# A change to a kernel

A Trainium2 kernel in Tile. Each change is traced through the code before it is run; then its result is given, and at the end why.

## The inputs

From the reference program:

~~~python
D_MODEL = 1024
BATCH = 1
SEQ = 256
DEPTH = 2
N_MIXERS = 2
N_CONV_LAYERS = (DEPTH + 1) // 2
N_MLA_LAYERS = DEPTH // 2
N_DENSE_LAYERS = (DEPTH + 1) // 2
N_MOE_LAYERS = DEPTH // 2
CONV_WIDTH = 3
N_HEADS = 8
QK_NOPE_DIM = 128
QK_ROPE_DIM = 64
QK_HEAD_DIM = QK_NOPE_DIM + QK_ROPE_DIM
V_HEAD_DIM = 128
Q_LORA_RANK = 384
KV_LORA_RANK = 256
ROPE_THETA = 10000.0
Q_BLOCK = 128
D_FF_DENSE = 2816
N_EXPERTS = 8
TOP_K = 2
D_FF_EXPERT = 2048
EPS = 1e-6
DEPTH_2 = 1
CHUNK = 64
MEM_LEN = 256
FOX_HEADS = 8
FOX_HEAD_DIM = 64
FOX_WIDTH = FOX_HEADS * FOX_HEAD_DIM
POOL_WIDTH = D_MODEL - FOX_WIDTH
POOL_WINDOWS = (2, 4, 8, 16)
POOL_GROUPS = len(POOL_WINDOWS)
POOL_GROUP_DIM = POOL_WIDTH // POOL_GROUPS
IN_COLS = 3 * FOX_WIDTH + POOL_WIDTH + FOX_HEADS
MEM_HEADS = 4
MEM_HEAD_DIM = 128
MEM_WIDTH = MEM_HEADS * MEM_HEAD_DIM
D_FF = ((-(-8 * D_MODEL // 3) + 255) // 256) * 256
_drawn_inputs = setup_inputs
def setup_inputs(seed=0):
    out = dict(first_inputs(seed))
    for name, value in second_inputs(seed + 1).items():
        if name != "x":
            out[name + "_2"] = value
    return out
def setup_inputs(seed=0):
    import zlib
    import numpy as np
    out = dict(_drawn_inputs(seed))
    spreads = {}
    factors = {'mla_q_a_norm': 8.0,
     'mla_kv_a_norm': 6.504,
     'mla_q_norm': 8.0,
     'mla_k_norm': 7.701,
     'g_q_fox_2': 6.218,
     'g_k_fox_2': 8.0,
     'g_mem_q_2': 8.0,
     'g_mem_kv_2': 8.0,
     'g_q_mem_2': 8.0,
     'g_k_mem_2': 8.0,
     'g_ffn_2': 8.0}
    for name, (base, spread) in spreads.items():
        noise = np.random.default_rng([zlib.crc32(name.encode()), seed]).standard_normal(out[name].shape)
        drawn = base * np.exp(spread * noise) if base else spread * noise
        out[name] = __import__('jax').numpy.asarray(drawn.astype(out[name].dtype))
    for name, factor in factors.items():
        out[name] = (out[name] * factor).astype(out[name].dtype)
    return out
~~~

## The kernel

This version passes the check below. Parts that the changes do not touch are left out, as marked.

~~~python
import math
from contextlib import ExitStack
import numpy as np
import concourse.bass as bass
import concourse.tile as tile
from concourse import mybir
from concourse.masks import make_identity
from concourse._compat import with_exitstack
F32 = mybir.dt.float32
F32R = mybir.dt.float32r
BF16 = mybir.dt.bfloat16
I32 = mybir.dt.int32
# ... lines 13 to 16 left out
PSUM = bass.MemoryType.PSUM
P = 128
D = 1024
S = 256
NT = S // P
KD = D // P
EPS = 1e-6
FF = 2816
NF = FF // P
NEG = -1e30
NH = 8
NOPE = 128
ROPE = 64
QK = NOPE + ROPE
QL = 384
KVL = 256
NE = 8
FE = 2048
CAP = 128
FH = 8
FD = 64
FW = 512
MH = 4
MD = 128
INV_FREQ = (10000.0 ** (-np.arange(0, ROPE, 2) / ROPE)).astype(np.float32)
TWO_PI = 2 * math.pi
C1 = 6.28125
C2 = float(np.float32(TWO_PI - C1))
C3 = float(np.float32(TWO_PI - C1 - C2))
# ... lines 46 to 57 stand in the diff
FFN_TAIL = ("f1 zp000 f2 zp010 zp001 zp011 zr00 zs00 f2 zp100 zr01 zs01 zp101 f2 zn0 zr10 f2 zp110 f1 zs10 zp111 "
    "zr11 zt zs11 zn1")
MLA_ORDER = ("b00 B a00 f2 w f2 p a10 a01 b01 c0 f2 f1 a11 f2 b10 c1 L0 b11 h0 L1 f2 h1 k00 l0 k01 f2 k10 l1 f2 "
    "k11 q00 f2 q01 n0 f1 r0 q10 q11 u0 f2 k20 R0 K0 Q0 r1 f1 k21 f1 f2 s00 s01 n1 m0 e0 u1 Q1 d00 q20 "
    "d01 K1 R1 q21 n2 r2 f2 s10 y01 f1 s11 f2 y00 m1 e1 u2 Q2 k30 q30 R2 d10 K2 d11 q31 f2 k31 y11 v0 n3 "
    "s21 y10 r3 s20 m2 f2 e2 u3 f1 Q3 d20 v1 d21 o0 f1 N0 K3 R3 s30 s31 f1 y20 f1 m3 e3 f2 o1 d30 d31 f2 "
    "f1 f1 f1 N1 N2 y30 y21 f2 y31 f1 v3 f1 f2 f2 v2 N3 f1 zp010 N4 f1 zp000 zp011 f1 zp001 zr00 zp110 "
    "zp100 zp101 zr01 zp111 zs00 zs01 zn0 zr10 f1 zs10 zr11 zt zs11 zn1")
ROUTE_ORDER = ("k00 f1 n0 w P0 k01 r0 n1 k10 r1 P1 R k11 K O S f2 f1 G0 f1 G1 f1 B f2")
TAIL_ORDER = ("v00 d00 d01 d10 d20 d11 h0 d21 f2 c00 h1 c10 v01 c11 zs10 f1 f2 f2 f2 zs00 zs11 c01 zs01 zn0 f1 zn1 "
    "v10 f2 zt f2 f2 f2 f1 v11 V f2")
FOX_ORDER = ("w b a000 a010 S00 a001 a100 F0 f1 f2 U00 a011 S01 F1 a101 f2 U01 D a111 S11 a110 a201 a200 S10 a210 "
    "f2 U11 U10 f2 C f2 Q0 V0 a211 f2 K0 f1 Q1 s00 f2 f2 f2 s01 m0 V1 f1 f1 e0 d00 g0 g1 K2 x0 y00 d01 f1 "
    "K1 f2 y01 x1 s11 s10 m1 v0 e1 Q2 d10 d11 f2 f1 f1 g3 f1 y10 g2 y11 s20 s21 v1 K3 f1 m2 f2 Q3 e2 d20 "
    "f2 d21 x3 x2 s30 y20 s31 m3 f2 e3 f1 d30 y21 d31 o0 y31 v2 y30 o1 zp010 f1 f2 v3 zp000 f1 zp001 f1 "
    "zr00 zp011 zp100 zr01 zs00 zs01 f2 zp101 f1 f1 f2 zn0 zr10 zp110 zt zp111 zr11 f2 zs10 zs11 zn1 f1")
MEM_ORDER = ("a00 a10 q0 Q0 w a01 f2 f1 a11 q1 s00 m00 s01 m01 e00 Q1 d00 s10 e01 m10 y00 s11 d01 y01 m11 e10 d10 "
    "v0 e11 y10 zp010 zp000 zp001 d11 f2 zr00 y11 f1 v1 zp011 zp100 zp110 zp101 zr01 zs00 zs01 zn0 f2 zt "
    "zr10 zp111 f1 zr11 zs10 f1 zs11 zn1 f2")
FFN2_HEAD = ("f2 f2 a00 a10 f2 f1 f2 w a20 f2 f1 a01 a21 a11 a30 a31 f1 f1 A f2 u04 f1 f2 f1 T f2 f2 u05 f2 f2 f1 "
    "f2 u06 o0 f2 f2 u07 o1 o2")
FFN2_TAIL = ("zp110 f1 f2 zp010 zp000 zp100 zp111 zp101 zp011 zp001 zr01 zr11 zr10 zr00 f1")
class Chunk:
    def __init__(self, src, cols):
        self.src, self.cols = src, cols
        self.raw = self.hi = self.lo = None
        self.first = self.last = None
# ... lines 85 to 92 stand in the diff
                return h[:, k - k0, s], l[:, k - k0, s]
class Body:
    def __init__(self, ctx, tc, t, out):
        self.ctx, self.tc, self.nc, self.t, self.out = ctx, tc, tc.nc, t, out
        ent = ctx.enter_context
        self.const = ent(tc.tile_pool(name="const", bufs=1))
        self.raw = ent(tc.tile_pool(name="raw", bufs=RAW))
        self.wsp = ent(tc.tile_pool(name="wsp", bufs=WSP))
        self.act = ent(tc.tile_pool(name="act", bufs=1))
        self.ps = ent(tc.tile_pool(name="ps", bufs=1, space=PSUM))
        self.n = 0
        self.steps = []
    def chunk(self, src, cols=2048):
        return Chunk(src, cols)
    def add(self, fn, *chunks, rate=None):
        for c in chunks:
            if c.first is None:
# ... lines 110 to 112 left out
    def run(self):
        order = list(dict.fromkeys(c for _, chunks, _ in self.steps for c in chunks))
        at = {c: i for i, c in enumerate(order)}
        self.loaded = done = need = 0
        def piece():
# ... lines 118 to 122 left out
                c.hi = self.wsp.tile([P, c.cols], F32R, tag="wh", name=f"wh{i}")
                c.lo = self.wsp.tile([P, c.cols], F32R, tag="wl", name=f"wl{i}")
            w = c.cols // PIECES
            w = slice(j * w, (j + 1) * w)
            self.split_to(c.hi[:, w], c.lo[:, w], c.raw[:, w])
            return done + 1
        def fill(n):
            nonlocal done
            for _ in range(n):
# ... lines 132 to 153 left out
        c.raw = self.raw.tile([P, c.cols], F32, tag="raw", name=f"raw{self.loaded}")
# ... lines 155 to 158 left out
    def bank(self, tag="b", dt=F32):
        self.n += 1
        return self.ps.tile([P, 512 if dt == F32 else 1024], dt, tag=tag, name=f"ps{self.n}", bufs=BANKS[tag])
    def buf(self, tag, shape, dt=F32):
        self.n += 1
        return self.act.tile(shape, dt, tag=tag, name=f"{tag}_{self.n}", bufs=TAGS.get(tag, 1 if tag.startswith("row") else 2))
    def split(self, src):
        n = src.shape[-1]
        if n == S:
            both = self.buf("w2", [P, 2, S], F32R)
            hi, lo = both[:, 0], both[:, 1]
        else:
            hi, lo = self.buf("w2", [P, n], F32R), self.buf("w2", [P, n], F32R)
        self.split_to(hi, lo, src)
        return hi, lo
    def split_to(self, hi, lo, src):
        self.nc.scalar.copy(hi, src)
        self.nc.vector.tensor_tensor(lo, src, hi.bitcast(F32), ALU.subtract)
    def mm3(self, ps, a, b, start, stop):
        mm = self.nc.tensor.matmul
# ... lines 179 to 184 stand in the diff
        self.nc.sync.dma_start(r, bass.AP(tensor=v.tensor, offset=v.offset + self.t["off"][name], ap=[[0, P], [1, n]]))
        return r
    def rstd(self, tag, ss, n, width):
        nc = self.nc
        v, r = self.buf(tag + "v", [P, n]), self.buf(tag + "r", [P, n])
        nc.vector.tensor_scalar(v, ss, 1.0 / width, EPS, op0=ALU.mult, op1=ALU.add)
        nc.gpsimd.tensor_tensor(r, v, self.mhalf[:, :n], ALU.pow)
        return r
    def setup(self, gain):
        nc, c = self.nc, self.const
        self.x = c.tile([P, NT, D], F32, name="x")
        for t in range(NT):
            nc.sync.dma_start(self.x[:, t], self.t["x"][t * P:(t + 1) * P])
            if t == 0:
                gain()
        self.ident = c.tile([P, P], F32, name="ident")
        make_identity(nc, self.ident)
        self.mhalf = c.tile([P, 16], F32, name="mhalf")
        nc.gpsimd.memset(self.mhalf, -0.5)
        b = self.bank("t")
        for i in range(WARM):
            nc.tensor.transpose(b[:, i % 4 * P:(i % 4 + 1) * P], self.ident, self.ident)
    def constants(self):
# ... lines 208 to 231 left out
        raw = self.buf("w2", [P, 2, KD, 8])
        nc.scalar.dma_start(raw, self.t["narrow"])
        both = c.tile([P, 2, KD, 16], F32R, name="nboth")
        nc.scalar.copy(both[:, :, :, :8], raw)
        nc.vector.tensor_tensor(both[:, :, :, 8:], raw, both[:, :, :, :8].bitcast(F32), ALU.subtract)
        self.router, self.wf = both[:, 0], both[:, 1]
    def rope_tables(self):
# ... lines 239 to 247 left out
        ang = self.buf("w2", [P, NT, R])
        for t in range(NT):
            nc.vector.tensor_scalar(ang[:, t], fr, posf[:, t:t + 1], None, op0=ALU.mult)
        n = self.buf("w2", [P, NT, R])
        ni = self.buf("w2", [P, NT, R], I32)
# ... lines 253 to 258 left out
        w = self.buf("w2", [P, NT, R])
        a2 = self.buf("w2", [P, NT, R])
# ... lines 261 to 273 left out
    def norm(self, gain, tag="n4"):
        return Norm(self, gain, None, None, tag)
    def closing(self, acc, work, nxt, first):
        chunks = list(dict.fromkeys(c for c, _, _ in work))
        def tile_(t, n, half):
            ts = slice(t * P, (t + 1) * P)
            if (t, n) not in acc:
                acc[t, n] = self.bank()
            for i, (c, r, get) in enumerate(work):
                if c is chunks[half]:
                    w = slice(r * D + n * 512, r * D + (n + 1) * 512)
                    h, l = get()
                    self.mm3(acc[t, n], (h[:, ts], l[:, ts]), c[w], first and i == 0, i == len(work) - 1)
# ... lines 287 to 291 left out
        return {"zp": lambda t, n, half: (lambda: tile_(t, n, half), chunks[half]), "zr": lambda t, n: (lambda: add(t, n),),
                **self.entering(nxt)}
    def entering(self, norm):
        return norm and {"zs": lambda t, n: (lambda: norm.stats(t, n),), "zn": lambda t: (lambda: norm.scale(t),),
                         "zt": lambda: (lambda: norm.turn(0),), "w": lambda: (lambda: norm.turn(1),)} or {}
    def project(self, acc, c, r, part, start):
        for t in range(NT):
            ts = slice(t * P, (t + 1) * P)
            for n in range(2):
                if start:
                    acc[t, n] = self.bank()
                w = slice(r * D + n * 512, r * D + (n + 1) * 512)
                self.mm3(acc[t, n], (part[0][:, ts], part[1][:, ts]), c[w], start, False)
    def conv(self, norm, nxt):
        nc, t_ = self.nc, self.t
        cin = [self.chunk(t_["conv_in"][i]) for i in range(12)]
        cout = [self.chunk(t_["conv_out"][i]) for i in range(4)]
# ... lines 309 to 331 stand in the diff
                self.project(acc, cout[d], r, got.pop(2 * d + r), d == 0 and r == 0)
        closing = self.closing(acc, [(cout[j // 2], j % 2, lambda j=j: got[j]) for j in range(4, 8)], nxt, False)
        self.play(CONV_HEAD, self.entering(norm))
        self.play(CONV_ORDER, {
            "x": lambda i, j: (lambda: features(10 * i + j), cin[10 * i + j]), "g": lambda j: (lambda: gated(j),),
            "o": lambda d: (lambda: out(d), cout[d]), "C": lambda: (self.constants,), "T": lambda: (self.rope_tables,), **closing})
    def ffn(self, norm, gu0, gu, down, nxt, orders):
        nc = self.nc
        c0 = [self.chunk(gu0[i]) for i in range(4)]
        cu = [self.chunk(gu[i]) for i in range(NF - 4)]
        cd = [self.chunk(down[i]) for i in range(NF // 2)]
        acc, got, rows = {}, {}, {}
        def row_part(i, t):
            if i % 2 == 0:
                rows[i // 2, t] = self.bank()
            for kk in range(4):
                k = 4 * (i % 2) + kk
                self.mm3(rows[i // 2, t], norm.xT(k, slice(t * P, (t + 1) * P)), c0[i][kk * 512:(kk + 1) * 512],
                         k == 0, k == KD - 1)
        def rows_act():
            hs = []
            for t in range(NT):
                sg, h = self.buf("w2", [P, 512]), self.buf("w2", [P, 512])
                nc.scalar.activation(sg, rows[0, t], AF.Silu)
                nc.vector.tensor_mul(h, sg, rows[1, t])
                hs.append(h)
            rows["h"] = hs
        def rows_turn():
            th, tl = self.buf("n4", [P, 4, S], F32R), self.buf("n4", [P, 4, S], F32R)
            for t in range(NT):
                b = self.bank("t")
                for k in range(4):
                    nc.tensor.transpose(b[:, k * P:(k + 1) * P], rows["h"][t][:, k * P:(k + 1) * P], self.ident)
                ts = slice(t * P, (t + 1) * P)
                self.split_to(th[:, :, ts], tl[:, :, ts], b.rearrange("p (k m) -> p k m", m=P))
# ... lines 367 to 380 stand in the diff
                self.project(acc, cd[d], r, got.pop(2 * d + r), d == 0 and r == 0)
        d = NF // 2 - 2
        step = self.closing(acc, [(cd[j // 2], j % 2, lambda j=j: got[j]) for j in range(2 * d, NF)], nxt, False)
        step.update({
            "a": lambda i, t: (lambda: row_part(i, t), c0[i]), "w": lambda: (lambda: norm.turn(1),),
            "A": lambda: (rows_act,), "T": lambda: (rows_turn,),
            "u": lambda i, j: (lambda: up(10 * i + j), cu[10 * i + j - 4]), "o": lambda d: (lambda: out(d), cd[d])})
        self.play(orders[0], step)
        for j in range(8, NF):
            self.add(lambda j=j: up(j), cu[j - 4])
            if j % 2 == 1 and j < NF - 1:
                d = (j - 3) // 2
                self.add(lambda d=d: out(d), cd[d])
        self.play(orders[1], step)
    def rows(self, acc, xT, c, k0, kn, cols, t, start, stop):
        if start:
            acc[t] = self.bank()
        for kk in range(kn):
            k = k0 + kk
            self.mm3(acc[t][:, :cols], xT(k, slice(t * P, (t + 1) * P)), c[kk * cols:(kk + 1) * cols],
                     start and kk == 0, stop and kk == kn - 1)
    def causal_scores(self, pairs):
        mm = self.nc.tensor.matmul
        b = self.bank()
        for t, o, d in ((0, b[:, :P], b[:, :P]), (1, b[:, P:384], b[:, 256:384])):
            ts = slice(t * P, (t + 1) * P)
            for i, (q, k) in enumerate(pairs):
                mm(o, lhsT=q[:, ts], rhs=k[:, :(t + 1) * P], start=i == 0, stop=False)
            mm(d, lhsT=self.identb, rhs=self.mask, start=False, stop=True)
        return b
    CUT = (0, slice(0, P)), (1, slice(P, 384))
# ... lines 412 to 417 left out
    def causal_exp(self, d, scale):
# ... lines 419 to 424 left out
        d["p"] = [self.buf("w2", [P, 384]) for _ in range(2)]
# ... lines 426 to 437 left out
    def causal_turn(self, d, h):
        nc = self.nc
        p = d["p"][h]
        b = self.bank("t")
        for c in range(3):
            nc.tensor.transpose(b[:, c * P:(c + 1) * P], p[:, c * P:(c + 1) * P], self.ident)
        pT = d["pT", h] = self.buf("w2", [P, 384])
        nc.scalar.copy(pT, b[:, :384])
    def causal_values(self, o, v, pT):
        mm = self.nc.tensor.matmul
        mm(o, lhsT=v[:, 0], rhs=pT[:, :S], start=True, stop=False)
        mm(o[:, P:], lhsT=v[:, 1], rhs=pT[:, S:], start=False, stop=True)
    def mla(self, norm, nxt, other):
# ... lines 451 to 461 left out
        def prepare():
            g["ch"], g["cl"] = self.buf("c6", [P, 5, S], F32R), self.buf("c6", [P, 5, S], F32R)
            g["kr"], g["ssr"] = self.buf("kr", [P, NT, ROPE]), self.buf("ssr", [P, NT])
        def latent(t, b, n, k0, gain):
            ss, dn, hn = self.buf("lss", [P, 1]), self.buf("q", [P, QL]), self.buf("q", [P, QL])
            nc.scalar.activation(self.buf("w2", [P, QL])[:, :n], b[:, :n], AF.Square, accum_out=ss)
# ... lines 468 to 471 left out
        def kv_latent(t):
            b = acckv[t]
            g["tkv", t] = latent(t, b, KVL, 3, g["kva"])
            nc.scalar.activation(self.buf("w2", [P, QL])[:, :ROPE], b[:, KVL:320], AF.Square,
                                 accum_out=g["ssr"][:, t:t + 1])
            kg = self.buf("kg", [P, 1, ROPE])
            nc.vector.tensor_mul(kg[:, 0], b[:, KVL:320], g["k"][:, NOPE:])
            self.rope(g["kr"][:, t:t + 1, None, :], kg[:, :, None, :], slice(t, t + 1), 1)
        def q_latent(t):
            g["tq", t] = latent(t, accq[t], QL, 0, g["qa"])
        def keys(c, t):
            ch, cl = g["ch"], g["cl"]
            if t == 0:
                st[c] = dict(k=self.buf("q", [P, NT, 2, QK]), v=self.buf("w2", [P, NT, 2, MD]),
                             ss=self.buf("pss", [P, 2, NT, 2]))
            k, v, ss = (st[c][n] for n in ("k", "v", "ss"))
            ts = slice(t * P, (t + 1) * P)
            b = self.bank()
            for i in range(2):
                self.mm3(b, (ch[:, 3 + i, ts], cl[:, 3 + i, ts]), ck[c][i * 512:(i + 1) * 512], i == 0, i == 1)
            bv = b.rearrange("p (h c d) -> p h c d", h=2, c=2)
            for h in range(2):
                nc.scalar.activation(self.buf("e1", [P, NOPE]), bv[:, h, 0], AF.Square, accum_out=ss[:, 1, t, h:h + 1])
            nc.scalar.copy(v[:, t], bv[:, :, 1])
            nc.vector.tensor_mul(k[:, t, :, :NOPE], bv[:, :, 0], g["k"][:, None, :NOPE].to_broadcast([P, 2, NOPE]))
        def queries(c, t):
# ... lines 498 to 501 left out
            ts = slice(t * P, (t + 1) * P)
            b = self.bank()
            for i in range(3):
                self.mm3(b[:, :384], (ch[:, i, ts], cl[:, i, ts]), cq[c][i * 384:(i + 1) * 384], i == 0, i == 2)
            bv = b[:, :384].rearrange("p (h d) -> p h d", d=QK)
            for h in range(2):
                nc.scalar.activation(self.buf("e1", [P, QK]), bv[:, h], AF.Square, accum_out=ss[:, 0, t, h:h + 1])
            nc.vector.tensor_mul(q[:, t], bv, g["q"][:, None, :].to_broadcast([P, 2, QK]))
        def norms(c):
            ss = st[c]["ss"]
            nc.vector.tensor_add(ss[:, 1], ss[:, 1], g["ssr"][:, :, None].to_broadcast([P, NT, 2]))
            st[c]["r"] = self.rstd("p", ss.rearrange("p a t h -> p (a t h)"), 8, QK)
        def rotate(c):
            d = st[c]
            qr, kr2 = self.buf("e1", [P, NT, 2, ROPE]), self.buf("e1", [P, NT, 2, ROPE])
            self.rope(qr, d["q"][:, :, :, NOPE:], slice(0, NT), 2)
            d["rope"] = qr, kr2
        def unit(c):
# ... lines 520 to 522 left out
            nc.vector.tensor_mul(d["rope"][1], g["kr"][:, :, None, :].to_broadcast([P, NT, 2, ROPE]),
                                 rk[:, :, :, None].to_broadcast([P, NT, 2, ROPE]))
            nc.vector.tensor_mul(k[:, :, :, :NOPE], k[:, :, :, :NOPE],
                                 rk[:, :, :, None].to_broadcast([P, NT, 2, NOPE]))
            rq = self.buf("prq", [P, 4])
            nc.vector.tensor_scalar(rq, r[:, :4], QK ** -0.5, None, op0=ALU.mult)
            d["rq"] = rq.rearrange("p (t h) -> p t h", h=2)
        def turn(c, w):
            d = st[c]
            b = self.bank("t")
            for i in range(2):
                for t in range(NT):
                    src = d["rope"][i][:, t].rearrange("p h d -> p (h d)") if w == "r" else d[w][:, t, i, :NOPE]
                    nc.tensor.transpose(b[:, i * S + t * P:i * S + (t + 1) * P], src, self.ident)
            o = d[w + "T"] = self.buf("w2", [P, 2, S])
            (nc.vector.tensor_copy if w == "q" else nc.scalar.copy)(o.rearrange("p h s -> p (h s)"), b)
        def scores(c, h):
            d = st[c]
            rs = slice(h * ROPE, (h + 1) * ROPE)
            d["b", h] = self.causal_scores([(d["qT"][:, h], d["kT"][:, h]), (d["rT"][rs, 0], d["rT"][rs, 1])])
# ... lines 543 to 549 stand in the diff
            hs = slice(2 * c, 2 * c + 2)
            self.split_to(g["oh"][:, hs], g["ol"][:, hs], o.rearrange("p (h s) -> p h s", s=S))
        def out(c):
            for r in range(2):
                self.project(acc, co[c], r, (g["oh"][:, 2 * c + r], g["ol"][:, 2 * c + r]), c == 0 and r == 0)
        step = self.closing(acc, [(co[j // 2], j % 2, lambda j=j: (g["oh"][:, j], g["ol"][:, j])) for j in range(4, 8)], nxt,
                            False)
        step.update({
            "a": lambda i, t: (lambda: self.rows(acckv, norm.xT, ca[i], 4 * i, 4, 320, t, i == 0, i == 1), ca[i]),
            "b": lambda i, t: (lambda: self.rows(accq, norm.xT, cb[i], 4 * i, 4, 384, t, i == 0, i == 1), cb[i]),
            "B": lambda: (begin,), "w": lambda: (lambda: norm.turn(1),), "p": lambda: (prepare,),
            "c": lambda t: (lambda: kv_latent(t),), "L": lambda t: (lambda: g["tkv", t](),),
            "h": lambda t: (lambda: q_latent(t),), "l": lambda t: (lambda: g["tq", t](),),
            "k": lambda c, t: (lambda: keys(c, t), ck[c]), "q": lambda c, t: (lambda: queries(c, t), cq[c]),
            "n": lambda c: (lambda: norms(c),), "r": lambda c: (lambda: rotate(c),), "u": lambda c: (lambda: unit(c),),
            "R": lambda c: (lambda: turn(c, "r"),), "Q": lambda c: (lambda: turn(c, "q"),),
            "K": lambda c: (lambda: turn(c, "k"),), "s": lambda c, h: (lambda: scores(c, h),),
# ... lines 567 to 572 left out
    def transposed(self, src, nk, xh, xl, t):
        b = self.bank("t")
        for k in range(nk):
            self.nc.tensor.transpose(b[:, k * P:(k + 1) * P], src[:, k * P:(k + 1) * P], self.ident)
        ts = slice(t * P, (t + 1) * P)
        self.split_to(xh[:, :nk, ts], xl[:, :nk, ts], b[:, :nk * P].rearrange("p (k m) -> p k m", m=P))
    def rope(self, dst, src, ts, nh):
# ... lines 580 to 583 left out
        tmp = self.buf("e1", [P, nt, nh, ROPE])
# ... lines 585 to 588 left out
    def moe(self, norm, nxt, other):
        nc, t_ = self.nc, self.t
        g = {}
        def parts(t):
            if t == 0:
                g["rh"], g["rl"] = self.buf("c6", [P, NT, D], F32R), self.buf("c6", [P, NT, D], F32R)
            self.split_to(g["rh"][:, t], g["rl"][:, t], norm.h[t])
        def narrow(t):
            ts = slice(t * P, (t + 1) * P)
            b = self.bank()
            for k in range(KD):
                xh, xl = norm.xT(k, ts)
                nc.tensor.matmul(b[:, :16], lhsT=xh, rhs=self.router[:, k], start=k == 0, stop=False)
                nc.tensor.matmul(b[:, :8], lhsT=xl, rhs=self.router[:, k, :8], start=False, stop=k == KD - 1)
            return b
        def route(t):
# ... lines 605 to 608 left out
            l2, l, p, m, s = (self.buf("r" + n, [P, NE]) for n in ("l2", "l", "p", "mx", "s"))
            nc.scalar.copy(l2, b[:, 8:16])
# ... lines 611 to 624 left out
        def rank():
            mask = g["mask"]
            b = self.bank()
            mm = nc.tensor.matmul
            mm(b[:, 0:8], lhsT=self.striu, rhs=mask[:, 0], start=True, stop=True)
            mm(b[:, 8:16], lhsT=self.onesb, rhs=mask[:, 0], start=True, stop=False)
            mm(b[:, 8:16], lhsT=self.striu, rhs=mask[:, 1], start=False, stop=True)
            mm(b[:, 16:24], lhsT=self.onesb, rhs=mask[:, 0], start=True, stop=False)
            mm(b[:, 16:24], lhsT=self.onesb, rhs=mask[:, 1], start=False, stop=True)
# ... lines 634 to 641 left out
        def overflow():
            most = nc.values_load(g["cnt"][0:1, 0:1], min_val=0, max_val=S)
            with self.tc.If(most > CAP):
                pos2 = self.buf("rpos2", [P, NT, NE])
                nc.vector.tensor_scalar(pos2, g["pos"], -float(CAP), None, op0=ALU.add)
# ... lines 647 to 649 left out
        step = {
            "n": lambda t: (lambda: g.update({("l", t): narrow(t)}),), "w": lambda: (lambda: norm.turn(1),),
# ... lines 652 to 658 left out
    def fox(self, norm, nxt):
# ... lines 660 to 672 left out
        def forget(t):
            ts = slice(t * P, (t + 1) * P)
            b = self.bank("t")
            for k in range(KD):
                xh, xl = norm.xT(k, ts)
                nc.tensor.matmul(b[:, :16], lhsT=xh, rhs=self.wf[:, k], start=k == 0, stop=False)
                nc.tensor.matmul(b[:, :8], lhsT=xl, rhs=self.wf[:, k, :8], start=False, stop=k == KD - 1)
            f2 = self.buf("f2", [P, FH])
            nc.vector.tensor_add(f2, g["bf"], b[:, 8:16])
            nc.vector.tensor_add(g["f"][:, t], f2, b[:, :8])
# ... lines 683 to 690 left out
        def sums():
            lf = g["lf"]
            b = self.bank("t")
# ... lines 694 to 703 left out
        def proj(i, ci, t):
            self.rows(acs[i], norm.xT, cin[2 * i + ci], 4 * ci, 4, FW, t, ci == 0, ci == 1)
        def square(i, t):
            av = acs[i][t].rearrange("p (h d) -> p h d", d=FD)
            sq, ss = self.buf("w2", [P, FH, FD]), self.buf("fss", [P, FH])
            qg = g["qg", i, t] = self.buf("w2", [P, FH, FD])
# ... lines 710 to 716 left out
        def vals(t):
            if t == 0:
                g["v"] = self.buf("n4", [P, NT, FW])
            nc.scalar.copy(g["v"][:, t], acs[2][t])
        def pooled(q):
            c = cpin[q // 2]
            if q == 0:
                g["zh"], g["zl"] = self.buf("n4", [P, 4, S], F32R), self.buf("n4", [P, 4, S], F32R)
            pb = self.bank("t")[:, :S]
            for i in range(KD):
                w = slice((q % 2 * KD + i) * P, (q % 2 * KD + i + 1) * P)
                self.mm3(pb, c[w], norm.xT(i), i == 0, i == KD - 1)
            win = 2 << q
            a = self.buf("e1", [P, 16 + S])
            nc.gpsimd.memset(a[:, :16], 0.0)
            nc.scalar.copy(a[:, 16:], pb)
            s, step = a, 1
            while step < win:
                n = self.buf("e1", [P, 16 + S])
# ... lines 736 to 739 left out
            m, e = self.buf("e1", [P, S]), self.buf("pe", [P, 16])
# ... lines 741 to 744 left out
        def mapped(q):
            ob = self.bank("t")[:, :S]
            self.mm3(ob, cpool[q * P:(q + 1) * P], g.pop(("m", q)), True, True)
            o = self.buf("e1", [P, S])
            nc.scalar.activation(o, ob, AF.Copy, scale=self.cols[:, 24 + q:25 + q])
            self.split_to(g["zh"][:, q], g["zl"][:, q], o)
        def turn(hp, i):
            b = self.bank("t")
# ... lines 753 to 755 left out
            d = g["T", hp, i] = self.buf("w2", [P, 2, S])
            (nc.scalar.copy if i else nc.vector.tensor_copy)(d[:W].rearrange("p h s -> p (h s)"), b[:W])
        def scores(hp, h):
            st.setdefault(hp, {})["b", h] = self.causal_scores([tuple(g["T", hp, i][:W, h] for i in range(2))])
        def values(hp):
            if hp == 0:
                g["fh"], g["fl"] = self.buf("c6", [P, 4, S], F32R), self.buf("c6", [P, 4, S], F32R)
            o = self.bank("t")
            d = st.pop(hp)
            for h in range(2):
                oo = o[:, h * S:(h + 1) * S]
                self.causal_values(oo, g["v"][:, :, hp * P:(hp + 1) * P], d["pT", h])
                ps = slice(h * FD, (h + 1) * FD)
                self.split_to(g["fh"][ps, hp], g["fl"][ps, hp], oo[ps])
# ... lines 770 to 775 left out
        step.update({
            "b": lambda: (begin,),
            "a": lambda i, ci, t: (lambda: proj(i, ci, t), cin[2 * i + ci]), "w": lambda: (lambda: norm.turn(1),),
            "S": lambda i, t: (lambda: square(i, t),), "U": lambda i, t: (lambda: unit(i, t),),
            "F": lambda t: (lambda: forget(t),), "D": lambda: (decay,), "C": lambda: (sums,), "V": lambda t: (lambda: vals(t),),
# ... lines 781 to 788 left out
    def mem_norm(self):
        nc = self.nc
        rows = [None] * NT
        def load(t):
            rows[t] = self.buf("n4", [P, D])
            nc.sync.dma_start(rows[t], self.t["mem"][t * P:(t + 1) * P])
        pieces = [(0, 3, "q"), (3, 3, "q"), (6, 2, "mx")]
        return Norm(self, "g_mem_kv", rows, pieces, "n4"), load
    def mem_rows(self, acc, out, gain, t):
        nc = self.nc
        if gain is None:
            nc.scalar.copy(out[:, t].rearrange("p h d -> p (h d)"), acc[t])
            return
        av = acc[t].rearrange("p (h d) -> p h d", d=MD)
        sq, ss, qg = self.buf("w2", [P, MH, MD]), self.buf("mss", [P, MH]), self.buf("w2", [P, MH, MD])
# ... lines 804 to 808 left out
    def mem_turn(self, src, tag):
        nc = self.nc
        d = self.buf(tag, [P, MH, S])
        for hp in range(2):
            b = self.bank("t")
# ... lines 814 to 816 left out
            (nc.vector.tensor_copy if hp else nc.scalar.copy)(d[:, 2 * hp:2 * hp + 2].rearrange("p h s -> p (h s)"), b)
        return d
    def mem(self, norm, nxt):
# ... lines 820 to 831 left out
        def query(t):
            av = aq[t].rearrange("p (h d) -> p h d", d=MD)
            ss, q = self.buf("mss", [P, MH]), self.buf("w2", [P, MH, MD])
            nc.vector.tensor_mul(q, av, g["q"][:, None, :].to_broadcast([P, MH, MD]))
            for h in range(MH):
                nc.scalar.activation(self.buf("e1", [P, MD]), av[:, h], AF.Square, accum_out=ss[:, h:h + 1])
            g["qr", t], g["r", t] = q, self.rstd("m", ss, MH, MD)
        def qturn(t):
            if t == 0:
                g["qT"] = self.buf("n4", [P, MH, S])
            b = self.bank("t")
# ... lines 843 to 845 left out
        def scores(t, c):
            b = g["b", t, c] = self.bank()
# ... lines 848 to 855 left out
        def exp(t, c):
# ... lines 857 to 861 left out
            p, b = self.buf("w2", [P, 2, S]), g.pop(("b", t, c))
            for i in range(2):
                h = slice(2 * c + i, 2 * c + i + 1)
# ... lines 865 to 872 left out
        def pturn(t, c):
            p = g.pop(("p", t, c))
            b = self.bank("t")
# ... lines 876 to 878 left out
            pT = g["pT", t, c] = self.buf("w2", [P, NT, 2, P])
            nc.scalar.copy(pT.rearrange("p i h m -> p (i h m)"), b)
        def values(t):
            if t == 0:
                g["oh"], g["ol"] = self.buf("c6", [P, MH, S], F32R), self.buf("c6", [P, MH, S], F32R)
            o = self.bank("t")
# ... lines 885 to 888 left out
            ts = slice(t * P, (t + 1) * P)
            self.split_to(g["oh"][:, :, ts], g["ol"][:, :, ts], o.rearrange("p (h m) -> p h m", m=P))
        def rows():
# ... lines 892 to 894 left out
            mn.g = self.row("g_mem_kv", D, "n4")
# ... lines 896 to 899 left out
        def project(ac, c, i, t):
            self.rows(ac, mn.xT, c[i], 4 * i, 4, 512, t, i == 0, i == 1)
        def kout():
            g["kr"] = self.buf("vm", [P, NT, MH, MD])
            for t in range(NT):
                self.mem_rows(ak, g["kr"], g["k"], t)
        def vout():
            g["v"] = self.buf("vm", [P, NT, MH, MD])
            for t in range(NT):
                self.mem_rows(av, g["v"], None, t)
        def kturn():
            g["kT"] = self.mem_turn(g["kr"], "mk")
# ... lines 912 to 917 left out
        def main():
            step = self.closing(acc, [(co[j // 2], j % 2, lambda j=j: (g["oh"][:, j], g["ol"][:, j])) for j in range(4)], nxt, True)
            step.update({
                "a": lambda i, t: (lambda: self.rows(aq, norm.xT, cq[i], 4 * i, 4, 512, t, i == 0, i == 1), cq[i]),
                "w": lambda: (lambda: norm.turn(1),), "q": lambda t: (lambda: query(t),), "Q": lambda t: (lambda: qturn(t),),
# ... lines 923 to 927 left out
class Norm:
    def __init__(self, body, gain, x, pieces, tag):
        self.b, self.name, self.x, self.tag = body, gain, x, tag
        self.cut = pieces or [(0, 4, "x8"), (4, 4, "x8")]
        self.whole = pieces is None
        self.h, self.ss, self.g = {}, {}, None
    def gain(self):
        self.g = self.b.row(self.name, D, "g4")
    def rows(self, t):
        return self.x[t] if self.x else self.b.x[:, t]
    def stats(self, t, n):
        b = self.b
        if n == 0:
            self.ss[t] = b.buf("nss", [P, 2])
        b.nc.scalar.activation(b.buf("w2", [P, 512]), self.rows(t)[:, n * 512:(n + 1) * 512], AF.Square,
                               accum_out=self.ss[t][:, n:n + 1])
    def scale(self, t):
        b, nc = self.b, self.b.nc
        ss = self.ss[t]
        v, w, r = (b.buf(n, [P, 1]) for n in ("nv", "nw", "nr"))
        nc.vector.tensor_add(v, ss[:, 0:1], ss[:, 1:2])
        nc.vector.tensor_scalar(w, v, 1.0 / D, EPS, op0=ALU.mult, op1=ALU.add)
        nc.gpsimd.tensor_tensor(r, w, b.mhalf[:, :1], ALU.pow)
        h = self.h[t] = b.buf(self.tag, [P, D])
        for n in range(2):
            s = slice(n * 512, (n + 1) * 512)
            nc.vector.scalar_tensor_tensor(h[:, s], self.rows(t)[:, s], r, self.g[:, s], op0=ALU.mult, op1=ALU.mult)
    def turn(self, t):
# ... lines 956 to 967 stand in the diff
    def __init__(self, sel, tiles):
        self.sel, self.tiles = sel, tiles
        self.per, self.n = tiles[0][0], sel.shape[2]
    def at(self, k):
        _, h, l = self.tiles[k // self.per]
        return h, l, k % self.per
    def of(self, i):
        def parts(k):
            h, l, k = self.at(k)
            return h[:, k, i], l[:, k, i]
        return parts
class Experts:
    def __init__(self, body, g, chunks):
        self.b, self.g, self.chunks = body, g, chunks
        self.backs = {}
    def select(self, experts):
        b, nc = self.b, self.b.nc
        n = len(experts)
        sel = b.buf("sel", [P, NT, n, CAP], F32R)
        for i, e in enumerate(experts):
            for t in range(NT):
                nc.vector.tensor_scalar(sel[:, t, i], b.iota, self.g["pos"][:, t, e:e + 1], None, op0=ALU.is_equal)
        per = KD // n
        return Gathered(sel, [(per, *(b.buf("n4", [P, per, n, CAP], F32R) for _ in range(2))) for _ in range(n)])
    def gather(self, a, j):
        b, nc = self.b, self.b.nc
        ps = b.bank("t")
        w, per = a.n * CAP, 4 // a.n
        for q in range(per):
            ks = slice((j * per + q) * P, (j * per + q + 1) * P)
            todo = [(self.g[r][:, t, ks], a.sel[:, t]) for t in range(NT) for r in ("rh", "rl")]
            for i, (rows, sel) in enumerate(todo):
                nc.tensor.matmul(ps[:, q * w:(q + 1) * w], lhsT=rows, rhs=sel.rearrange("p i m -> p (i m)"),
                                 start=i == 0, stop=i == len(todo) - 1)
        h, l, k = a.at(j * per)
        b.split_to(h[:, k:k + per], l[:, k:k + per], ps.rearrange("p (k i m) -> p k i m", i=a.n, m=CAP))
    def back(self, a, i):
        b, nc = self.b, self.b.nc
        ps = b.bank("t")
        for t in range(NT):
            nc.tensor.transpose(ps[:, t * P:(t + 1) * P], a.sel[:, t, i].bitcast(F32), b.ident)
        back = b.buf("e1", [P, S], F32R)
        nc.scalar.copy(back, ps[:, :S])
        return back
    def product(self, acc, c, k0, a, n_k, ns=(0, 1)):
        for kk in range(2):
            k = k0 + kk
            for n in ns:
                w = slice(kk * D + n * 512, kk * D + (n + 1) * 512)
                self.b.mm3(acc[n], a(k), c[w], k == 0, k == n_k - 1)
    def act(self, g, u, to=None):
        b, nc = self.b, self.b.nc
        h = []
        for n in range(2):
            sg, hn = [w[:, n] for w in to] if to else [b.buf("w2", [P, 512]) for _ in range(2)]
            nc.scalar.activation(sg, g[n], AF.Silu)
            nc.vector.tensor_mul(hn, sg, u[n])
            h.append(hn)
        return h
    def turn(self, h, th, tl, k0, n):
        b, nc = self.b, self.b.nc
        ps = b.bank("t")
        for k in range(4):
            nc.tensor.transpose(ps[:, k * P:(k + 1) * P], h[n][:, k * P:(k + 1) * P], b.ident)
        ks = slice(k0 + 4 * n, k0 + 4 * n + 4)
        b.split_to(th[:, ks], tl[:, ks], ps.rearrange("p (k m) -> p k m", m=P))
    def combine(self, e, ys, back, t, n):
        b, nc = self.b, self.b.nc
        ps = b.bank("t")
        bt = back[:, t * P:(t + 1) * P]
        nc.tensor.matmul(ps, lhsT=bt, rhs=ys[n][0], start=True, stop=False)
        nc.tensor.matmul(ps, lhsT=bt, rhs=ys[n][1], start=False, stop=True)
        xs = b.x[:, t, n * 512:(n + 1) * 512]
        nc.vector.scalar_tensor_tensor(xs, ps, self.g["gate"][:, t, e:e + 1], xs, op0=ALU.mult, op1=ALU.add)
    def two(self):
        return [self.b.bank(), self.b.bank()]
    def first(self):
        self.next = self.select((0, 1))
    def plan(self, nxt, other):
        b = self.b
        s = {}
# ... lines 1049 to 1055 stand in the diff
                th, tl = s["th"], s["tl"]
                s["t"] = lambda k: (th[:, k], tl[:, k])
            if i % 4 == 0 and i < 20:
                s["acc"] = self.two()
                s["gu"] = s.get("gu", [])[-1:] + [s["acc"]]
            if i < 16:
                self.product(s["acc"], c, 2 * (i % 4), s["a"], KD)
            else:
                self.product(s["acc"], c, 2 * (i - 16), s["t"], FE // P, ns)
        def side(e, i):
            if e and 1 <= i <= 4:
                self.combine(*s["late"], (i - 1) % 2, (i - 1) // 2)
            if i in (7, 15):
                s["h"] = self.act(*s["gu"])
            if i in (9, 10):
                self.turn(s["h"], s["th"], s["tl"], 0, i - 9)
            if i in (17, 18):
                self.turn(s["h"], s["th"], s["tl"], 8, i - 17)
# ... lines 1074 to 1098 left out
        if other:
            step.update(v=lambda i, t: other[f"v{i}{t}"], V=lambda: other["vout"])
        b.play(TAIL_ORDER, step)
        if not nxt:
            for t in range(NT):
                b.add(lambda t=t: b.nc.sync.dma_start(b.out[t * P:(t + 1) * P], b.x[:, t]))
    def slow(self):
        b, nc = self.b, self.b.nc
        for e in range(NE):
            def product(acc, at, a, n_k):
                for k in range(n_k):
                    for n in range(2):
                        w = slice(k % 2 * D + n * 512, k % 2 * D + (n + 1) * 512)
                        raw = b.buf("w2", [P, 512])
                        nc.sync.dma_start(raw, b.t["moe"][24 * e + at + k // 2][:, w])
                        b.mm3(acc[n], a(k), b.split(raw), k == 0, k == n_k - 1)
            sel = self.select((e,))
# ... lines 1116 to 1122 stand in the diff
                product(u, 8 * half + 4, sel.of(0), KD)
                h = self.act(g, u, [b.buf("n4", [P, 2, 512]) for _ in range(2)])
                for n in range(2):
                    self.turn(h, th, tl, 8 * half, n)
            y = self.two()
            product(y, 16, lambda k: (th[:, k], tl[:, k]), FE // P)
            hi, lo = (b.buf("n4", [P, 2, 512], F32R) for _ in range(2))
            for n in range(2):
                b.split_to(hi[:, n], lo[:, n], y[n])
            for t in range(NT):
                for n in range(2):
                    self.combine(e, [(hi[:, n], lo[:, n]) for n in range(2)], back, t, n)
def run_body(ctx, tc, t, out, upto):
    b = Body(ctx, tc, t, out)
    ctx.enter_context(tc.manual_schedule())
    names = ["norm_mix0", "norm_ffn0", "norm_mix1", "norm_ffn1", "g_mix", "g_mem_q", "g_ffn"]
    norms = [b.norm(n) for n in names[:upto]] + [None]
# ... lines 1140 to 1164 left out
def pack(i):
# ... lines 1166 to 1168 left out
    rows, at = [], 0
# ... lines 1170 to 1185 left out
    cols[:, 0:24] = i["conv_w"][0].reshape(3, KD, P).transpose(2, 1, 0).reshape(P, 24)
    cols[:, 24:28] = i["pool_scale_2"][0].reshape(4, P).T
    a["cols"] = cols
    ft = feature_tiles(i["conv_w_in"][0])
    order = [f for j in range(KD) for f in (KD + j, 2 * KD + j, j)]
# ... lines 1191 to 1207 left out
    a["moe"] = np.concatenate([c for e in range(NE) for c in (
        cols_moving(mg[e], 2, 0, D), cols_moving(mu[e], 2, 0, D),
        cols_moving(mg[e], 2, D, FE), cols_moving(mu[e], 2, D, FE), cols_moving(md[e], 2))])
# ... lines 1211 to 1215 left out
    a["narrow"] = np.ascontiguousarray(narrow.reshape(2, KD, P, 8).transpose(2, 0, 1, 3))
# ... lines 1217 to 1223 left out
    g2 = i["w_gate_up_2"][0]
    gate_up("gu2", g2[:, :FF], g2[:, FF:])
# ... lines 1226 to 1244 left out
~~~

## The check

Each version is built for the chip and then run in the instruction-level simulator with its race detector on. The run must end, and the outputs must be finite and agree with the reference within bounds. A version can fail by a data race, a semaphore race, a deadlock, NaN or inf, wrong values, a read of memory that it has not written, or a refusal by the build. The simulator fills memory that was never written with NaN and refuses most reads of bytes that still belong to an earlier tile. Tile gives a tile its slot at its first write; tiles of one tag take their slots in the order in which the code first writes them, while other ready work may be reordered; a deadlock over slots is found when the kernel is built. The race detector takes semaphore waits and drains, with what follows from them, as order. Queue order serves between TensorE's matmuls and transposes, except in the row-tile case below; on another engine it does not order a compute instruction's write after an earlier compute instruction's read, whatever the distance. It also counts as data races, when nothing orders them, two engines on one PSUM bank and 32-partition quadrant, reads included; two matmuls from different row tiles of one tiling mode into one bank and quadrant; and two Pool instructions in which different Q7 cores both read or both write the same 16 partitions, the cores being counted from each operand's start partition. A wait on an engine's compute instruction covers its earlier compute instructions. Most reads of SBUF or PSUM bytes last written under another tensor's name are refused, padding included.

## Change 1, to the kernel above

~~~diff
--- before.py
+++ after.py
@@ -46,12 +46,12 @@
 RAW, WSP = 4, 3
 PIECES = 2
 AHEAD = 2, 2
-TAGS = dict(x8=2, n4=4, g4=1, c6=2, e1=6, q=4, w2=11, mk=1, vm=1, sel=2, mx=2, kr=1, ssr=1)
+TAGS = dict(x8=1, n4=4, g4=1, c6=2, e1=6, q=4, w2=11, mk=1, vm=1, sel=2, mx=2, kr=1, ssr=1)
 BANKS = dict(b=6, t=2)
 WARM = 26
 CONV_HEAD = ("zs00 zs01 zn0 zs10 zt f1 zs11 zn1 w")
-CONV_ORDER = ("x00 x01 f1 f2 T x02 f2 x03 f2 f2 f2 C x04 f2 x05 g0 x06 g1 f2 f1 g2 x07 f1 f2 f1 f1 x08 o0 g3 f1 f2 "
-    "f1 f1 g4 f2 x09 g5 x10 x11 f2 f1 o1 g6 g7 f2 zp000 f2 zp010 zp100 zp110 f2 zp001 zp011 f1 zr00 zp101 "
+CONV_ORDER = ("x00 x01 f1 f2 C x02 f2 x03 f2 g0 f2 x04 f2 g1 f2 x05 g2 f2 T x06 g3 f1 f2 x07 f1 g4 f2 x08 f1 f1 o0 g5 "
+    "f2 f1 x09 f2 f1 x10 g6 f2 x11 f2 f1 o1 g7 f2 zp000 f2 zp010 zp100 zp110 f2 zp001 zp011 f1 zr00 zp101 "
     "zr01 zp111 zs00 zs01 zn0 f1 f1 f2 zt zr10 f1 f2 f2 zs10 f1 zr11 f1 f1 zs11 zn1 f1")
 FFN_HEAD = ("f1 f2 a00 f2 f1 a10 f2 f1 w a20 f1 f2 a21 a01 a30 f2 a31 f2 a11 f1 f2 f2 f2 f1 f1 f2 A u04 f2 f2 f2 "
     "f1 T f2 u05 f1 f1 f1 o0 o1 f2 f2 f2 f2 o2 f1 f2 f2 u06 f1 f2 u07 f1 f2 f1 f2 f1")
@@ -85,8 +85,9 @@
     def __getitem__(self, s):
         return self.hi[:, s], self.lo[:, s]
 class Parts:
-    def __init__(self, pieces):
+    def __init__(self, pieces, both=None):
         self.pieces = pieces
+        self.both = both
     def __call__(self, k, s=slice(0, S)):
         for k0, n, h, l in self.pieces:
             if k0 <= k < k0 + n:
@@ -179,6 +180,21 @@
         mm(ps, lhsT=a[0], rhs=b[0], start=start, stop=False)
         mm(ps, lhsT=a[1], rhs=b[0], start=False, stop=False)
         mm(ps, lhsT=a[0], rhs=b[1], start=False, stop=stop)
+    def wide(self, ps, w, xT):
+        mm = self.nc.tensor.matmul
+        for k in range(KD):
+            x = xT.both[:, k].rearrange("p c s -> p (c s)")
+            h, l = w(k)
+            if k < KD - 1:
+                mm(ps, lhsT=h, rhs=x, start=k == 0, stop=False)
+            mm(ps[:, :S], lhsT=l, rhs=x[:, :S], start=False, stop=False)
+            if k == KD - 1:
+                mm(ps, lhsT=h, rhs=x, start=False, stop=True)
+    def halves(self, ps):
+        o = self.buf("e1", [P, S])
+        self.nc.scalar.copy(o, ps[:, S:])
+        self.nc.vector.tensor_add(o, o, ps[:, :S])
+        return o
     def row(self, name, n, tag=None):
         r = self.buf(tag or "row" + name, [P, n])
         v = self.t["rows"]
@@ -309,23 +325,20 @@
         feat, got, acc = {}, {}, {}
         def features(i):
             c = cin[i]
-            b = self.bank("b" if i % 3 != 1 else "t")
             for h in range(2):
-                o = feat[2 * i + h] = b[:, h * S:(h + 1) * S]
-                for k in range(KD):
-                    w = slice((h * KD + k) * P, (h * KD + k + 1) * P)
-                    self.mm3(o, c[w], norm.xT(k), k == 0, k == KD - 1)
+                o = feat[2 * i + h] = self.bank("t" if h and (i % 2 or i > 8) else "b")
+                self.wide(o, lambda k: c[(h * KD + k) * P:(h * KD + k + 1) * P], norm.xT)
         def gated(j):
             oc, ou, ob = (feat.pop(3 * j + i) for i in range(3))
             cw = self.cols[:, 0:24].rearrange("p (j w) -> p j w", w=3)
-            cs, v, y, z = (self.buf("e1", [P, n]) for n in (S, S + 2, S, S))
-            nc.scalar.copy(cs, oc)
+            cs, us = self.halves(oc), self.halves(ou)
+            v, y, z = (self.buf("e1", [P, n]) for n in (S + 2, S, S))
             nc.gpsimd.memset(v[:, :2], 0.0)
-            nc.vector.tensor_mul(v[:, 2:], cs, ou)
+            nc.vector.tensor_mul(v[:, 2:], cs, us)
             nc.vector.tensor_scalar(y, v[:, :S], cw[:, j, 0:1], None, op0=ALU.mult)
             for q in (1, 2):
                 nc.vector.scalar_tensor_tensor(y, v[:, q:q + S], cw[:, j, q:q + 1], y, op0=ALU.mult, op1=ALU.add)
-            nc.vector.tensor_mul(z, y, ob)
+            nc.vector.tensor_mul(z, y, self.halves(ob))
             got[j] = self.split(z)
         def out(d):
             for r in range(2):
@@ -367,14 +380,12 @@
             for k in range(4):
                 got[k] = th[:, k], tl[:, k]
         def up(j):
-            b = self.bank()
+            b = [self.bank("t" if j % 2 else "b") for _ in range(2)]
             for i in range(2):
-                for k in range(KD):
-                    w = slice((i * KD + k) * P, (i * KD + k + 1) * P)
-                    self.mm3(b[:, i * S:(i + 1) * S], cu[j - 4][w], norm.xT(k), k == 0, k == KD - 1)
+                self.wide(b[i], lambda k: cu[j - 4][(i * KD + k) * P:(i * KD + k + 1) * P], norm.xT)
             sg, h = self.buf("e1", [P, S]), self.buf("e1", [P, S])
-            nc.scalar.activation(sg, b[:, :S], AF.Silu)
-            nc.vector.tensor_mul(h, sg, b[:, S:])
+            nc.scalar.activation(sg, self.halves(b[0]), AF.Silu)
+            nc.vector.tensor_mul(h, sg, self.halves(b[1]))
             got[j] = self.split(h)
         def out(d):
             for r in range(2):
@@ -543,7 +554,8 @@
         def values(c):
             d = st.pop(c)
             if c == 0:
-                g["oh"], g["ol"] = self.buf("x8", [P, NH, S], F32R), self.buf("x8", [P, NH, S], F32R)
+                o = self.buf("x8", [P, 2, NH, S], F32R)
+                g["oh"], g["ol"] = o[:, 0], o[:, 1]
             o = self.bank("t")
             for h in range(2):
                 self.causal_values(o[:, h * S:(h + 1) * S], d["v"][:, :, h], d["pT", h])
@@ -956,12 +968,13 @@
         b, nc = self.b, self.b.nc
         if t == 0:
             if self.whole:
-                h, l = b.buf("x8", [P, KD, S], F32R), b.buf("x8", [P, KD, S], F32R)
+                both = b.buf("x8", [P, KD, 2, S], F32R)
+                h, l = both[:, :, 0], both[:, :, 1]
                 self.pieces = [(k0, n, h[:, k0:k0 + n], l[:, k0:k0 + n]) for k0, n, _ in self.cut]
             else:
                 self.pieces = [(k0, n, b.buf(tag, [P, n, S], F32R), b.buf(tag, [P, n, S], F32R))
                                for k0, n, tag in self.cut]
-            self.xT = Parts(self.pieces)
+            self.xT = Parts(self.pieces, both if self.whole else None)
         for k0, n, h, l in self.pieces:
             b.transposed(self.h[t][:, k0 * P:(k0 + n) * P], n, h, l, t)
 class Gathered:
@@ -1049,7 +1062,8 @@
         def work(e, i, ns=(0, 1)):
             c = self.chunks[24 * e + i]
             if i == 0:
-                s["th"], s["tl"] = (b.buf("x8", [P, FE // P, CAP], F32R) for _ in range(2))
+                both = b.buf("x8", [P, 2, FE // P, CAP], F32R)
+                s["th"], s["tl"] = both[:, 0], both[:, 1]
                 if e % 2 == 0:
                     s["pair"] = self.next
                 s["a"] = s["pair"].of(e % 2)
@@ -1116,7 +1130,8 @@
             for j in range(2):
                 self.gather(sel, j)
             back = self.back(sel, 0)
-            th, tl = (b.buf("x8", [P, FE // P, CAP], F32R) for _ in range(2))
+            both = b.buf("x8", [P, 2, FE // P, CAP], F32R)
+            th, tl = both[:, 0], both[:, 1]
             for half in range(2):
                 g, u = self.two(), self.two()
                 product(g, 8 * half, sel.of(0), KD)
~~~

### Trace

1. Hunks in order.
- `TAGS`: `x8` goes from 2 slots to 1. `CONV_ORDER`: `C`, `T` and `g0` to `g6` move among the `x` steps.
- `Parts` gains `both`.
- New `wide` (matmuls into one full bank) and `halves` (an `e1` tile from one bank).
- `features`: one bank per feature, tag `b` or `t`. `gated` reads its banks through `halves`.
- `up`: two banks, `t` for odd j and `b` for even j.
- `values` in `mla`, `Norm.turn`, `work` and `slow`: one `x8` tile replaces a hi/lo pair.

2. Size of `x8`. `both` is [P, 8, 2, 256] fp32, 8·2·256·4 = 16384 bytes. The `mla` tile is 2·8·256·4 = 16384 and `[P, 2, FE // P, CAP]` is 2·16·128·4 = 16384. Two slots of 8192 become one of 16384, so the space is unchanged.

3. Can one slot of `x8` make a cycle? A new tile must wait until every reader of the old one is done.
- Conv: all `x` steps stand before `zt`, and the closing reads `got` from `w2`.
- FFN: the `up` calls precede `orders[1]`, so `zt` follows the last reader.
- MLA: `values(0)` (v0) comes after all `a` and `b` steps, which read `norm.xT`. Its `zt` comes after `zp111`, the last `zp` in that string.
- MoE: `work(e, 0)` names the new tile, but its first write is `self.turn(s["h"], ...)` at `side(e, 9)`, after the earlier expert's products in the printed numbering. In `TAIL_ORDER` all `d` steps precede `zt`.
- Mem and Fox keep their outputs in `c6` and `n4`; `zt` there follows the `a`, `F` and `g` readers of `xT`.
The old pair also needed both members released, so no lifetime got longer than a pair's.

4. Views of `both`. `h = both[:, :, 0]` is [P, KD, S] with a k step of 512 elements. `transposed` writes `xh[:, :nk, ts]`: dims 4 (step 512) by 128 (step 1), legal for ScalarE and VectorE. `norm.xT(k, ts)` still gives a contiguous 128-column stationary operand. `both[:, k]` is [P, 2, S] with steps 256 and 1, so `"p c s -> p (c s)"` merges into 512 columns. `both` is read outside the `if self.whole` branch only through the conditional expression, so the mem norm never evaluates an unbound name. All norms made by `norm(gain)` pass `None` for pieces, hence conv and ffn have `both`.

5. Are all of those bytes written before `wide` reads 512 columns? `turn(0)` writes columns 0–127 of hi and lo for all k, `turn(1)` columns 128–255. `CONV_HEAD` ends with `w`; in both FFN heads `w` precedes `u04`. Covered.

6. `wide` by hand. k=0: h·[xh|xl] with start over 512 columns, which clears and sets the bank's bits; then l·xh onto columns 0–255, accumulating. k=3: both accumulate. k=7: l·xh first, then h over all 512 with `stop=True`. Left half: h·xh + l·xh; right half: h·xl. The sum is exactly `mm3`'s three products. The Trainium skill's PSUM page limits an output to 512 fp32 columns in one bank and holds that flagless matmuls add where the bit is set; both hold. The lambdas over `h` and `i` are called inside their own loop trip, so late binding does no harm.

7. `halves`. `nc.scalar.copy(o, ps[:, S:])`, then `tensor_add(o, o, ps[:, :S])`. Do ACT and DVE collide on the bank, reads included? The add reads `o`, which the copy wrote, so Tile's wait orders the bank reads. VectorE has one PSUM input here, as the skill's PSUM page demands. The in-place output coincides exactly with its input. The PE's next use waits for the tile's release.

8. Banks in conv, `b` = 6 and `t` = 2. Feature 2i takes b; 2i+1 takes t when i is odd or above 8.
- x00–x03: b holds f0,f1,f2,f4,f5,f6 (6); t holds f3,f7 (2). Exactly full; g0 frees f0,f1,f2.
- x04: b 5. g1 frees f3,f4,f5: b 3, t 1. x05: b 4, t 2. g2: b 2 (f9,f10), t 1 (f11).
- x06: b 4. g3: b 2, t 0. x07: b 3, t 1. g4 frees f12–f14: b 0, t 1.
- x08 (i=8, second half in b): b 2. o0 adds four accumulators: b 6. g5: b 4, t 0.
- x09: b 5, t 1. x10: b 6, t 2. g6 frees f18,f19,f20: b 4, t 1. x11: b 5, t 2. g7 leaves only the accumulators.
Never above the slots, and each release lies earlier in the code than the bank that needs it. Whether `constants` takes a bank is left out; at C, b has 3 and t has 1 in use.

9. Banks in ffn. Four `rows` banks plus u04's two make 6. `A` frees the four; o0 then takes four accumulators. After that even j uses the two remaining b banks, odd j the two t banks. `T` takes t banks before u05, and `zt` takes them after u21. No oversubscription.

10. `e1`, 6 slots. `gated` writes cs, us, v, y, the ob half, z in that order: six, with cs and us dead after `v`. The `up` body writes o, sg, o, h. Sizes are at most 1032 bytes, below the 1088 of `[P, 16 + S]`. No tile waits on a later one.

11. Moved steps. `self.cols` is used by g0 and made in `C`, which now precedes x02. `T` follows g2 with three `got` tiles in `w2`, leaving 8 of 11; the five printed temporaries fit, though some of that body is left out. At o0 five `got` tiles are live (0–4), then at most five again after g6. o0 needs got 0,1 and o1 got 2,3, all made earlier. Whether `constants` needs anything from `rope_tables` is left out; no printed line shows it.

12. `values`: `o` is rebound to a bank only after `g["oh"], g["ol"]` were taken. `th[:, ks]` and `g["oh"][:, hs]` keep their shapes.

13. Weighing. No fault was found. The riskiest new access is the two-engine reading of one bank in `halves`, closed by `tensor_add(o, o, ps[:, :S])` depending on the copy. The next is the exactly full set of banks at x03 and x10, closed by the count in step 8. What remains is the hidden `w2` use in `rope_tables`. The forecast is a pass.

Verdict before the run: it passes the check (chance of passing: 86 in 100).

### Result

The version passed the check. It also gave the right result on a Trainium2 chip.

## Why change 1 passed

A near version deadlocked:

~~~text
DeadlockException: Deadlock detected!
Tile ps34_328 (needed by I-329, InstMatmult from kernel.py::189) is waiting for a slot of tag 't' of pool 'ps' (bufs=2); all of that tag's slots are held by ps24_204, ps26_246.
Tile wh5_389 (needed by I-391, InstTensorCopy from kernel.py::176) is waiting for a slot of tag 'wh' of pool 'wsp' (bufs=3); all of that tag's slots are held by wh2_263, wh3_269, wh4_347.
Tile raw9_397 (needed by I-398, InstDMACopy from kernel.py::158) is waiting for a slot of tag 'raw' of pool 'raw' (bufs=4); all of that tag's slots are held by raw5_227, raw6_273, raw7_351, raw8_393.
[cut]
~~~

From that version to this one:

~~~diff
--- before.py
+++ after.py
@@ -51,6 +51,6 @@
 WARM = 26
 CONV_HEAD = ("zs00 zs01 zn0 zs10 zt f1 zs11 zn1 w")
-CONV_ORDER = ("x00 x01 f1 f2 T x02 f2 x03 f2 f2 f2 C x04 f2 x05 g0 x06 g1 f2 f1 g2 x07 f1 f2 f1 f1 x08 o0 g3 f1 f2 "
-    "f1 f1 g4 f2 x09 g5 x10 x11 f2 f1 o1 g6 g7 f2 zp000 f2 zp010 zp100 zp110 f2 zp001 zp011 f1 zr00 zp101 "
+CONV_ORDER = ("x00 x01 f1 f2 C x02 f2 x03 f2 g0 f2 x04 f2 g1 f2 x05 g2 f2 T x06 g3 f1 f2 x07 f1 g4 f2 x08 f1 f1 o0 g5 "
+    "f2 f1 x09 f2 f1 x10 g6 f2 x11 f2 f1 o1 g7 f2 zp000 f2 zp010 zp100 zp110 f2 zp001 zp011 f1 zr00 zp101 "
     "zr01 zp111 zs00 zs01 zn0 f1 f1 f2 zt zr10 f1 f2 f2 zs10 f1 zr11 f1 f1 zs11 zn1 f1")
 FFN_HEAD = ("f1 f2 a00 f2 f1 a10 f2 f1 w a20 f1 f2 a21 a01 a30 f2 a31 f2 a11 f1 f2 f2 f2 f1 f1 f2 A u04 f2 f2 f2 "
@@ -327,5 +327,5 @@
             c = cin[i]
             for h in range(2):
-                o = feat[2 * i + h] = self.bank("t" if h else "b")
+                o = feat[2 * i + h] = self.bank("t" if h and (i % 2 or i > 8) else "b")
                 self.wide(o, lambda k: c[(h * KD + k) * P:(h * KD + k + 1) * P], norm.xT)
         def gated(j):
~~~

The place nearest to breaking is conv's PSUM banks: `wide` gives each feature its own bank, with six `b` slots and two `t` slots. Two lines keep it right together: `self.bank("t" if h and (i % 2 or i > 8) else "b")`, and the order that puts `g0` between `x03` and `x04`. Eight features then fill exactly six `b` and two `t`, and `g0` returns three `b` before `x04`.

The near version used `self.bank("t" if h else "b")` with `g0` after `x05`. Features 1 and 3 took both `t` slots, so feature 5 in `x02` wanted a third. Its message fits: `ps34_328` waits for `t`, held by `ps24_204` and `ps26_246` (likely feature 5, and features 1 and 3). `wh5_389`, a `split_to` copy that `x05` needs, waits because `wh2_263`, likely the weights of the stalled `x02`, is not released. On ScalarE it stands ahead of `g0`'s first copy, so likely `g0` never frees the banks.

Neither hunk alone keeps the demand before `g0` within the slots (neither was run alone): the old order asks for twelve features before `g0` against eight slots, and the old tag rule still asks for four `t` (features 1, 3, 5 and 7) before the new `g0` against two. The deciding rule, slots per tag taken at first write, comes from the stated check and the message.

The trace in hindsight. Step 8 decided it. Recounted, its counts hold at each listed step: full at `x03` (6 and 2), at `o0` (6 `b`) and at `x10` (6 and 2), each release standing earlier in the order than the next demand. Step 11 rests on left-out lines for `self.cols` being made in `C`, for `constants` needing nothing from `rope_tables`, and for the full `w2` use there; step 8 likewise for any bank `constants` takes. The pass settles these doubts for the build and simulator, and the separate chip run gave the right result. Step 7's two-engine access to one bank was correctly closed by the add's dependence on the copy.

To carry over. When a change gives each result its own PSUM bank, count live banks per tag along the written order up to each release. Check too whether copies queued ahead of the releasing step wait on buffers held by the stalled matmul.
